# A change to a kernel

A Trainium2 kernel in Tile. Each change is traced through the code before it is run; then its result is given, and at the end why.

## The inputs

From the reference program:

~~~python
D_MODEL = 1024
BATCH = 1
SEQ = 1024
DEPTH = 1
MIX_WIDTH = D_MODEL
CONV_CH = MIX_WIDTH // 2
RWKV_CH = MIX_WIDTH - CONV_CH
RWKV_HEAD = 64
RWKV_HEADS = RWKV_CH // RWKV_HEAD
CONV_WIDTH = 31
LORA_W = 64
LORA_A = 64
LORA_G = 128
RWKV_PROJ = 3 * RWKV_CH + LORA_W + LORA_A + LORA_G
IN_PROJ = 2 * CONV_CH + RWKV_PROJ
RWKV_SPLITS = [RWKV_CH, 2 * RWKV_CH, 3 * RWKV_CH, 3 * RWKV_CH + LORA_W, 3 * RWKV_CH + LORA_W + LORA_A]
PEER_HEADS = 8
PEER_NKEYS = 128
PEER_EXPERTS = PEER_NKEYS * PEER_NKEYS
PEER_DQ = 256
PEER_TOPK = 16
PEER_CHUNK = 128
RMS_EPS = 1e-6
LN_EPS = 1e-5
GN_EPS = 64e-5
kernel_name = 'hymba_conv_rwkv7_peer_adaln_block'
F32 = jnp.float32
_drawn_inputs = setup_inputs
def setup_inputs(seed: int = 0) -> dict:
    key = jax.random.key(seed)
    ks = iter(jax.random.split(key, 32))
    def nrm(shape, scale):
        return scale * jax.random.normal(next(ks), shape, jnp.float32)
    def gain(shape):
        return 1.0 + nrm(shape, 0.02)
    L = DEPTH
    return {
        'x': nrm((BATCH, SEQ, D_MODEL), 1.0),
        'c': nrm((BATCH, D_MODEL), 1.0),
        'ada_w': nrm((L, D_MODEL, 6 * D_MODEL), D_MODEL ** -0.5),
        'ada_b': nrm((L, 6 * D_MODEL), 0.02),
        'norm_mix_g': gain((L, D_MODEL)),
        'w_in': nrm((L, D_MODEL, IN_PROJ), D_MODEL ** -0.5),
        'conv_dw_w': nrm((L, CONV_WIDTH, CONV_CH), CONV_WIDTH ** -0.5),
        'conv_dw_b': nrm((L, CONV_CH), 0.02),
        'conv_ln_w': gain((L, CONV_CH)),
        'conv_ln_b': nrm((L, CONV_CH), 0.02),
        'rwkv_mu': jax.random.uniform(next(ks), (L, RWKV_PROJ), jnp.float32),
        'rwkv_w0': jax.random.uniform(next(ks), (L, RWKV_CH), jnp.float32, -6.0, 1.0),
        'rwkv_w2': nrm((L, LORA_W, RWKV_CH), 0.5 * LORA_W ** -0.5),
        'rwkv_a0': nrm((L, RWKV_CH), 0.1),
        'rwkv_a2': nrm((L, LORA_A, RWKV_CH), 0.5 * LORA_A ** -0.5),
        'rwkv_g2': nrm((L, LORA_G, RWKV_CH), LORA_G ** -0.5),
        'rwkv_k_k': 0.85 + nrm((L, RWKV_CH), 0.02),
        'rwkv_k_a': gain((L, RWKV_CH)),
        'rwkv_r_k': nrm((L, RWKV_HEADS, RWKV_HEAD), 0.1),
        'rwkv_gn_w': gain((L, RWKV_CH)),
        'rwkv_gn_b': nrm((L, RWKV_CH), 0.02),
        'w_out': nrm((L, MIX_WIDTH, D_MODEL), MIX_WIDTH ** -0.5),
        'norm_ffn_g': gain((L, D_MODEL)),
        'peer_w_q': nrm((L, D_MODEL, PEER_HEADS * PEER_DQ), D_MODEL ** -0.5),
        'peer_sub_keys': nrm((L, PEER_HEADS, 2, PEER_NKEYS, PEER_DQ // 2), (PEER_DQ // 2) ** -0.5),
        'peer_u': nrm((L, PEER_EXPERTS, D_MODEL), D_MODEL ** -0.5),
        'peer_v': nrm((L, PEER_EXPERTS, D_MODEL), (PEER_HEADS * PEER_TOPK) ** -0.5),
        'final_g': gain((D_MODEL,)),
    }
def setup_inputs(seed=0):
    import zlib
    import numpy as np
    out = dict(_drawn_inputs(seed))
    spreads = {}
    factors = {'ada_b': 3.018,
     'norm_mix_g': 5.505,
     'conv_dw_b': 64.0,
     'conv_ln_w': 64.0,
     'conv_ln_b': 64.0,
     'rwkv_w2': 18.248,
     'rwkv_a0': 5.381,
     'rwkv_k_k': 24.2,
     'rwkv_k_a': 3.486,
     'rwkv_gn_w': 64.0,
     'rwkv_gn_b': 64.0,
     'norm_ffn_g': 64.0,
     'final_g': 9.455,
     'peer_w_q': 3.251,
     'peer_sub_keys': 3.223,
     'peer_u': 3.934,
     'peer_v': 3.241}
    for name, (base, spread) in spreads.items():
        noise = np.random.default_rng([zlib.crc32(name.encode()), seed]).standard_normal(out[name].shape)
        drawn = base * np.exp(spread * noise) if base else spread * noise
        out[name] = __import__('jax').numpy.asarray(drawn.astype(out[name].dtype))
    for name, factor in factors.items():
        out[name] = (out[name] * factor).astype(out[name].dtype)
    return out
~~~

## The kernel

This version passes the check below. Parts that the changes do not touch are left out, as marked.

~~~python
import math
from contextlib import ExitStack
import concourse.bass as bass
import concourse.tile as tile
from concourse import mybir
from concourse.masks import make_identity
from concourse._compat import with_exitstack
F32 = mybir.dt.float32
F32R = mybir.dt.float32r
I32 = mybir.dt.int32
U32 = mybir.dt.uint32
AF = mybir.ActivationFunctionType
ALU = mybir.AluOpType
AX = mybir.AxisListType
PSUM = bass.MemoryType.PSUM
DRAM = bass.MemoryType.DRAM
T = 1024
D = 1024
KB = D // 128
TAPS = 31
C = 64
NH = 8
TOPK = 16
def _groups():
    out, ends, n = [], [], 0
    for lo, hi in ((0, TOPK // 2), (TOPK // 2, TOPK)):
        for a in range(hi):
            b0, b1 = lo // (a + 1), hi // (a + 1)
            if b0 == b1:
                continue
            if out and len(ends) == (lo > 0) and out[-1][2:] == [b0, b1 - b0] and out[-1][0] + out[-1][1] == a:
                out[-1][1] += 1
            else:
                out.append([a, 1, b0, b1 - b0])
            n += b1 - b0
        ends.append(n)
    return out, ends
GROUPS, (NCAND8, NCAND) = _groups()
RMS_EPS = 1e-6
LN_EPS = 1e-5
GN_EPS = 64e-5
NEG = -3.0e38
ESCALE = -math.exp(-0.5)
COLS = {}
_o = 0
for _n, _w in (("c", 8), ("g_mix", 8), ("g_ffn", 8), ("g_fin", 8), ("mu", 14), ("dw_b", 4), ("ln_w", 4),
               ("ln_b", 4), ("k_k", 4), ("k_a", 4), ("r_k", 4), ("gn_w", 4), ("gn_b", 4), ("a0", 4),
               ("dw_w", 4 * TAPS), ("ada_b", 48)):
    COLS[_n] = (_o, _w)
    _o += _w
NCOL = _o
MACROS = [128, 128, 256, 256, 256]
GATHER = (0, 3, 6, 7)
GE = 4
RUN_EXPERTS = True
BIAS = {('use', 'DVE'): 0.0, ('useg', 'POOL'): 0.0, ('a', 'PE'): 0.0}
DoneDict = dict
ORDER = 'blcdaghy'
ROWS, PSA, CONV = 3, 2, 'vvgg'
HG = (2, 8)
AHEAD = {('fetch', None): 1000, ('use', None): 1000, ('useg', None): 1000, ('b', None): 2500, ('d', None): 2000,
         ('g', None): 2000, ('h', None): 2000, ('c', None): 1500, ('taps', None): 300}
FIRST = {'a': 3000, 'b': 2000, 'l': 1500, 'c': 500, 'd': 1000}
LEAD = 'xs'
HU = 2
SHARE = 4
GVP, GAP = 1.5, 1.5
class Op:
    __slots__ = ("eng", "fn", "a", "k", "outs", "ins", "dur", "lag", "dma")
    def __init__(self, eng, fn, a, k, outs, ins, dur, lag, dma=0.0):
        self.eng, self.fn, self.a, self.k, self.outs, self.ins = eng, fn, a, k, outs, ins
        self.dur, self.lag, self.dma = dur, lag, dma
class Wait:
    __slots__ = ("cond",)
    def __init__(self, cond):
        self.cond = cond
def _free(ap):
    n = 1
    for s in list(ap.shape)[1:]:
        n *= int(s)
    return n
def _isap(x):
    return isinstance(x, bass.AP)
class Eng:
    def __init__(self, name, eng):
        self._n, self._e = name, eng
    def __getattr__(self, m):
        fn = getattr(self._e, m)
        n = self._n
        def make(*a, **k):
            aps = [x for x in a if _isap(x)] + [x for x in k.values() if _isap(x)]
            out = k.get("out", a[0] if a else None)
            outs = [out.name]
            if n == "PE":
                mov = a[2] if len(a) > 2 else k["in_"]
                cols = _free(mov)
                st = a[1]
                cols = max(cols, _free(st))
                if m == "transpose" or (int(st.shape[0]) <= 64 and _free(st) <= 64):
                    dur = cols * 0.85
                elif mov.dtype == F32:
                    dur = cols * 1.68
                else:
                    dur = max(cols * 0.422, 107)
                lag = 330
            elif n == "ACT":
                dur = _free(out) / 1.2 + 93 + 92 * sum(_free(x) == 1 for x in aps if x is not out)
                if any(x.space == PSUM for x in aps):
                    dur -= 44
                lag = 100
            elif n == "DVE":
                f = _free(out)
                if m == "tensor_reduce":
                    f = _free(a[1])
                elif m in ("max", "max_index"):
                    f = _free(a[-1])
                if m == "reciprocal":
                    dur = f * 6.3 + 70
                elif m in ("tensor_scalar", "tensor_copy", "memset") and all(x.space != PSUM for x in aps):
                    dur = (f / 2 + 66) / 0.96
                else:
                    dur = (f + 66) / 0.96
                if m in ("tensor_scalar", "scalar_tensor_tensor"):
                    dur += 60 * sum(_free(x) == 1 for x in aps if x is not out)
                if "accum_out" in k or m == "tensor_tensor_reduce":
                    outs.append((k.get("accum_out") if "accum_out" in k else a[-1]).name)
                lag = 90
            else:
                f = _free(out)
                if m == "tensor_scalar":
                    dur = f * 2.5 + 260 + (295 if k.get("op1") else 0)
                elif m == "tensor_copy":
                    dur = f * 3.33 + 120
                else:
                    dur = f * 2.14 + 115
                lag = 100
            ins = [x.name for x in aps]
            return Op(n, fn, a, k, outs, ins, dur, lag)
        return make
class Issue:
    def __init__(self):
        self.free = {}
        self.wr = {}
        self.ac = {}
        self.rings = {}
        self.busy = [(0.0, 0.0)]
        self.heads = {}
        self.over = set()
        self.by = {}
        self.bias = {}
        self.ahead = {}
        self.chain, self.first = {}, {}
        self.lead, self.behind, self.last = {}, {}, None
        self.cur = None
    def tile(self, pool, shape, dt, name, tag, bufs):
        t = pool.tile(shape, dt, name=name, tag=tag, bufs=bufs)
        ring = self.rings.setdefault((id(pool), tag), [])
        if len(ring) >= bufs:
            old = ring.pop(0)
            self.wr[t.name] = self.ac.get(old, 0.0)
            self.by[t.name] = None
        ring.append(t.name)
        return t
    def start(self, op):
        s = self.free.get(op.eng, 0.0)
        for n in op.ins:
            if self.by.get(n) != op.eng:
                s = max(s, self.wr.get(n, 0.0))
        return s
# ... lines 170 to 206 left out
    def go(self, streams, until=None):
        until = until or (lambda: all(u in self.over for u in streams))
        heads = self.heads
        while not until():
            best, moved = None, False
            for st in streams:
                if st in self.over:
                    continue
                h = heads.get(st)
                while h is None or (isinstance(h, Wait) and h.cond()):
                    h = next(st, self)
                    moved = True
                    if h is self:
                        self.over.add(st)
                        break
                heads[st] = h
                if h is self or isinstance(h, Wait):
                    continue
                s = self.start(h) + self.bias.get((st, h.eng), 0.0)
                if best is None or s < best[0] - 1e-9:
                    best = (s, st)
            if best is None and moved:
                continue
            if best is None:
                assert until(), "streams wait for each other: " + " ".join(u.__name__ for u in streams if u not in self.over)
                break
# ... lines 233 to 236 left out
def block_kernel(ctx, tc, xT, cols, ada_w, w_in, w0, w2a2, g2, w_out, w_q, keysT, peer_uv, peer_uT, outT, dbg=None):
# ... lines 238 to 240 left out
    V, A, PE, G = Eng("DVE", nc.vector), Eng("ACT", nc.scalar), Eng("PE", nc.tensor), Eng("POOL", nc.gpsimd)
    def LD(out, in_):
        nb = _free(out) * 4 * int(out.shape[0])
        return Op("SP", nc.sync.dma_start, (out, in_), {}, [out.name], [in_.name, out.name], 60, 0, dma=nb / 360.0)
    def ST(out, in_):
        nb = _free(out) * 4 * int(out.shape[0])
        return Op("ACT", nc.scalar.dma_start, (out, in_), {}, [out.name], [in_.name, out.name], 60, 0, dma=nb / 360.0)
    def GA(out, src, idx):
        return Op("POOL", nc.gpsimd.indirect_dma_start, (),
                  dict(out=out, out_offset=None, in_=src, in_offset=bass.IndirectOffsetOnAxis(ap=idx, axis=0)),
                  [out.name], [idx.name, out.name], 1050, 0, dma=2920.0)
    const = ctx.enter_context(tc.tile_pool(name="const", bufs=1))
    gat = ctx.enter_context(tc.tile_pool(name="gat", bufs=1))
    dram = ctx.enter_context(tc.tile_pool(name="dram", bufs=1, space=DRAM))
    psumC = ctx.enter_context(tc.tile_pool(name="psumC", bufs=1, space=PSUM))
    sel = ctx.enter_context(tc.tile_pool(name="sel", bufs=1))
    first = ExitStack()
    const1 = first.enter_context(tc.tile_pool(name="const1", bufs=1))
    act = first.enter_context(tc.tile_pool(name="act", bufs=1))
    rw = first.enter_context(tc.tile_pool(name="rw", bufs=1))
    gts = first.enter_context(tc.tile_pool(name="gts", bufs=1))
    psum = first.enter_context(tc.tile_pool(name="psum", bufs=1, space=PSUM))
    psumD = first.enter_context(tc.tile_pool(name="psumD", bufs=1, space=PSUM))
    second = {}
    def tl(pool, shape, name, tag=None, bufs=1, dt=F32):
        return iss.tile(pool, shape, dt, name, tag or name, bufs)
    def pA():
        return tl(psum, [128, 512], "pA", bufs=PSA)
    def pB(shape=(128, 4, 128)):
        return tl(psum, list(shape), "pB", bufs=3)
    def pC():
        return tl(psumC, [128, 512], "pC", bufs=1)
    def pL():
        return tl(psum, [128, 512], "pL", bufs=1)
    def pD():
        return tl(psumD, [128, 512], "pD", bufs=1)
    def pO(n):
        return pC() if n % 2 else tl(second["psum"], [128, 512], "po", bufs=1)
    def dump(name, ap):
        if dbg is not None and name in dbg:
            nc.sync.dma_start(dbg[name], ap)
    NT = sum(MACROS) // 128
    GT_ = [i for i in range(NT) if i in GATHER]
    DT_ = [i for i in range(NT) if i not in GATHER]
    ND = len(DT_)
    NTD = 128 * ND
    WB = 4
    SB = 2
    XB = 3
    CB = {}
    done = DoneDict(x1=0, xblk=0, taps=0, s=0, sused=0, xs=0, yin=0, ymt=0, conv=0, B=0, ym=0, sel=0, ada=0, fetch=0, used=0, lock=0, G=0)
    def soonest(*ways):
        return min(ways, key=lambda w: iss.free.get(w[-2]._n, 0.0) + w[-1])[0]
    def lock():
        return Wait(lambda: not done["lock"])
    vec, gps = nc.vector, nc.gpsimd
    col = const.tile([128, NCOL], F32, name="col")
    nc.sync.dma_start(col, cols)
    def cv(name, i=0, n=None):
        o, w = COLS[name]
        return col[:, o + i:o + i + (w - i if n is None else n)]
    ident = const.tile([128, 128], F32, name="ident")
    make_identity(nc, ident)
    onesD = const.tile([128, 128], F32, name="onesD")
    vec.memset(onesD, 1.0 / D)
    onesC = const1.tile([128, 128], F32, name="onesC")
    vec.memset(onesC, 1.0 / 512)
    oneh = const1.tile([128, 128], F32, name="oneh")
# ... lines 309 to 311 left out
    oneh64 = const1.tile([128, 128], F32, name="oneh64")
    vec.tensor_scalar(oneh64, oneh, 1.0 / 64, None, op0=ALU.mult)
    def select(out, src, pattern, base, cm, op, fill=0.0):
        gps.affine_select(out=out, in_=src, pattern=pattern, base=base, channel_multiplier=cm,
                          compare_op=op, fill=fill)
    MID = C // 2 - 1
    tri = const1.tile([128, 2, 128], F32, name="tri")
    scr = iss.tile(gat, [128, 128], F32, "scr", "row", ROWS)
    scr2 = iss.tile(gat, [128, 128], F32, "scr2", "row", ROWS)
# ... lines 321 to 331 left out
    gmask = const1.tile([128, 2, C], F32, name="gmask")
# ... lines 333 to 339 left out
    idc = const1.tile([128, C], F32, name="idc")
    vec.tensor_copy(idc[0:64], ident[0:64, 0:64])
    vec.tensor_copy(idc[64:128], ident[64:128, 64:128])
    NLEV = int(math.log2(C))
    lmask = const1.tile([128, NLEV, C], I32, name="lmask")
    work = iss.tile(gat, [128, 4, C], I32, "work", "row", ROWS)
    pidx, sidx, m1, m2 = (work[:, k] for k in range(4))
    gps.iota(pidx, pattern=[[0, C]], base=0, channel_multiplier=1)
    gps.iota(sidx, pattern=[[1, C]], base=0, channel_multiplier=0)
    vec.tensor_scalar(pidx, pidx, C - 1, None, op0=ALU.bitwise_and)
    for k in range(NLEV):
        vec.tensor_scalar(m1, pidx, k, None, op0=ALU.arith_shift_right)
        vec.tensor_scalar(m2, sidx, k, 1, op0=ALU.arith_shift_right, op1=ALU.bitwise_or)
        vec.tensor_tensor(lmask[:, k, :], m1, m2, op=ALU.is_equal)
        vec.tensor_scalar(m2, sidx, k, None, op0=ALU.arith_shift_right)
        vec.tensor_tensor(m1, m1, m2, op=ALU.not_equal)
        vec.tensor_tensor(lmask[:, k, :], lmask[:, k, :], m1, op=ALU.mult)
    lmaskT = const1.tile([128, NLEV, C], I32, name="lmaskT")
    for k in range(NLEV):
        vec.tensor_scalar(m1, sidx, C - 1, k, op0=ALU.bitwise_and, op1=ALU.arith_shift_right)
        vec.tensor_scalar(m2, pidx, k, 1, op0=ALU.arith_shift_right, op1=ALU.bitwise_or)
        vec.tensor_tensor(lmaskT[:, k, :], m1, m2, op=ALU.is_equal)
        vec.tensor_scalar(m2, pidx, k, None, op0=ALU.arith_shift_right)
        vec.tensor_tensor(m1, m1, m2, op=ALU.not_equal)
        vec.tensor_tensor(lmaskT[:, k, :], lmaskT[:, k, :], m1, op=ALU.mult)
    iota = const.tile([128, 128], F32, name="iota")
    gps.iota(iota, pattern=[[1, 128]], base=0, channel_multiplier=0, allow_small_or_imprecise_dtypes=True)
    w0b = const1.tile([128, 512], F32, name="w0b")
    w2a2_sb = const1.tile([128, 512], F32, name="w2a2_sb")
    g2_sb = const1.tile([128, 512], F32, name="g2_sb")
    epsc = {}
    for i, e in enumerate((RMS_EPS, LN_EPS, GN_EPS)):
        epsc[e] = const.tile([128, 1], F32, name="eps%d" % i)
        vec.memset(epsc[e], e)
    onemu = const1.tile([128, 14], F32, name="onemu")
    vec.tensor_scalar(onemu, cv("mu"), -1.0, 1.0, op0=ALU.mult, op1=ALU.add)
    oneka = const1.tile([128, 4], F32, name="oneka")
# ... lines 377 to 379 left out
    sc_col = const1.tile([128, 8], F32, name="sc_col")
# ... lines 381 to 383 left out
    ones1 = const1.tile([128, 1], F32, name="ones1")
    vec.memset(ones1, 1.0)
    sc_bc = iss.tile(gat, [128, 8, 128], F32, "sc_bc", "u2", 1)
    vec.tensor_copy(sc_bc, sc_col.unsqueeze(2).to_broadcast([128, 8, 128]))
    modc = const.tile([128, 48], F32, name="modc")
    a_mix = const1.tile([128, 8], F32, name="a_mix")
    a_ffn = const.tile([128, 8], F32, name="a_ffn")
    SH1, SC1, GT1, SH2, SC2, GT2 = (modc[:, 8 * i:8 * i + 8] for i in range(6))
    carry = const1.tile([128, 14], F32, name="carry")
    vec.memset(carry, 0.0)
    halo = const1.tile([128, 4, TAPS - 1], F32, name="halo")
    vec.memset(halo, 0.0)
    S = const1.tile([128, 4, 64], F32, name="S")
    vec.memset(S, 0.0)
    def weights(src, wtag):
        wt = []
        for hf in range(2):
            wt.append(tl(act if wtag == "A" else sel, [128, 4, 128], "wt" + wtag, bufs=WB))
            yield LD(wt[hf], src[:, 4 * hf:4 * hf + 4])
        return lambda k: wt[k // 4][:, k % 4, :]
# ... lines 404 to 431 left out
    def rsqrt(out, t, x, eps):
        yield A.activation(out, x, AF.Abs_reciprocal_sqrt, bias=epsc[eps] if eps else 0.0)
        yield V.scalar_tensor_tensor(t, x, eps, out, op0=ALU.add, op1=ALU.mult)
        yield V.scalar_tensor_tensor(t, t, -0.5, out, op0=ALU.mult, op1=ALU.mult)
        yield V.scalar_tensor_tensor(out, t, 1.5, out, op0=ALU.add, op1=ALU.mult)
    def mods(x, acol, shcol, n, pool, tag, ps):
        yield from norm(x, n, pool, tag, ps)
        yield from affine(x, acol, shcol)
    def norm(x, n, pool, tag, ps, wide=None):
        if wide is not None:
            yield A.activation(wide, x, AF.Square)
        for k in range(KB):
            if wide is None:
                sq = tl(pool, [128, n], "sq" + tag)
                yield A.activation(sq, x[:, k, :], AF.Square)
            yield PE.matmul(ps[:, :n], onesD, sq if wide is None else wide[:, k, :], start=k == 0, stop=k == KB - 1)
        rs = tl(sel, [128, n], "rsC", tag="qT") if tag == "C" else tl(pool, [128, n], "rs" + tag)
        sq = tl(pool, [128, n], "sq" + tag)
        yield from rsqrt(rs, sq, ps[:, :n], RMS_EPS)
        kn = 1024 // n
        for k in range(0, KB, kn):
            yield V.tensor_tensor(x[:, k:k + kn, :], x[:, k:k + kn, :],
                                  rs.unsqueeze(1).to_broadcast([128, kn, n]), op=ALU.mult)
    def affine(x, acol, shcol):
        for k in range(KB):
            if shcol is not None:
                yield A.activation(x[:, k, :], x[:, k, :], AF.Identity, scale=acol[:, k:k + 1],
                                   bias=shcol[:, k:k + 1])
            else:
                yield A.activation(x[:, k, :], x[:, k, :], AF.Copy, scale=acol[:, k:k + 1])
    xT_v = xT.rearrange("(k p) t -> p k t", p=128)
    outT_v = outT.rearrange("(k p) t -> p k t", p=128)
    XS, YM, YIN, SC, SEL = {}, {}, {}, {}, {}
    def stream_a():
# ... lines 466 to 470 left out
        yield V.scalar_tensor_tensor(a_mix, SC1, 1.0, cv("g_mix"), op0=ALU.add, op1=ALU.mult)
        yield LD(w0b, w0.to_broadcast([128, 512]))
        yield LD(w2a2_sb, w2a2)
        yield LD(g2_sb, g2)
# ... lines 475 to 479 left out
        nt, i0 = n // 128, t0 // 128
# ... lines 481 to 490 left out
        def proj(b):
            wt = yield from weights(w_in[b], "A")
            ps = pA()
            for k in range(KB):
                yield PE.matmul(ps[:, :n], wt(k), u[:, k, :], start=k == 0, stop=k == KB - 1)
            return ps[:, :n]
# ... lines 497 to 520 left out
    def stream_l():
        t0 = 0
        for n in MACROS:
            yield from macro_l(t0, n)
            t0 += n
    def macro_l(t0, n):
        nt, i0 = n // 128, t0 // 128
# ... lines 528 to 536 left out
        yield A.copy(rs, ps)
        yield V.tensor_tensor(cb, cb, rs.unsqueeze(1).to_broadcast([128, 4, n]), op=ALU.subtract)
        ps = pL()[:, :n]
        for c in range(4):
# ... lines 541 to 544 left out
        yield from rsqrt(rs, sq, ps, LN_EPS)
        yield V.tensor_tensor(cb, cb, rs.unsqueeze(1).to_broadcast([128, 4, n]), op=ALU.mult)
        yield Wait(lambda: done["ymt"] >= i0 + nt)
        for c in range(4):
# ... lines 549 to 556 left out
    def taps_pe(yin, o, c, n):
        ps = pL()[:, :n]
        for j in range(TAPS):
            if j % 2 == 0:
                dg = tl(act, [128, 2, 128], "dg", tag=("sqL", "rsL")[j // 2 % 2])
            yield A.activation(dg[:, j % 2, :], ident, AF.Copy, scale=cv("dw_w", c * TAPS + j, 1))
            if j % 2 or j == TAPS - 1:
                for q in range(j - j % 2, j + 1):
                    yield PE.matmul(ps, dg[:, q % 2, :], yin[:, c, q:q + n], start=q == 0, stop=q == TAPS - 1)
        yield A.activation(o, ps, AF.Identity, bias=cv("dw_b", c, 1))
    def taps_pool(yin, o, c, n):
        yield A.activation(o, yin[:, c, 0:n], AF.Identity, scale=cv("dw_w", c * TAPS, 1), bias=cv("dw_b", c, 1))
        for j in range(1, TAPS):
            t = tl(act, [128, 256], "tap", bufs=2)[:, :n]
            yield A.activation(t, yin[:, c, j:j + n], AF.Copy, scale=cv("dw_w", c * TAPS + j, 1))
            yield G.tensor_tensor(o, o, t, op=ALU.add)
    def taps_dve(yin, o, c, n):
        yield V.tensor_scalar(o, yin[:, c, 0:n], cv("dw_w", c * TAPS, 1), cv("dw_b", c, 1),
                              op0=ALU.mult, op1=ALU.add)
        for j in range(1, TAPS):
            yield V.scalar_tensor_tensor(o, yin[:, c, j:j + n], cv("dw_w", c * TAPS + j, 1), o,
                                         op0=ALU.mult, op1=ALU.add)
    def stream_taps(kind):
        t0 = 0
        for n in MACROS:
            yield Wait(lambda: t0 in CB)
            for c in range(4):
                if CONV[c] == kind:
                    yin, cb = CB[t0]
                    yield from dict(p=taps_pe, g=taps_pool, v=taps_dve)[kind](yin, cb[:, c, :], c, n)
                    done["taps"] += n // 128
            t0 += n
    def stream_y():
        for i in range(NT):
            yield Wait(lambda: done["ym"] >= i - 2)
            YM[i] = tl(act, [128, 8, 128], "ym", bufs=3)
            done["ymt"] = i + 1
    def stream_b():
        for i in range(NT):
            yield from rwkv_tile(i)
            done["B"] = i + 1
    def rt(name, tag=None, shape=(128, 4, 128)):
        return tl(rw, list(shape), name, tag=tag)
    def have(i, n):
        m = sum(1 for k in range(len(MACROS)) if sum(MACROS[:k + 1]) <= 128 * i)
        return lambda: done["xblk"] >= sum(MACROS[:m]) // 128 * 14 + MACROS[m] // 128 * n
    def rwkv_tile(i):
# ... lines 604 to 612 left out
        yield V.tensor_tensor(z, pz, w0b, op=ALU.add)
# ... lines 614 to 616 left out
        yield A.activation(z, z, AF.Tanh, scale=0.5)
        yield V.tensor_scalar(z, z, 0.5, 0.5, op0=ALU.mult, op1=ALU.add)
# ... lines 619 to 621 left out
        P = rt("P", "P")
# ... lines 623 to 646 left out
        yield PE.matmul(pn, oneh, t1, start=True, stop=True)
# ... lines 648 to 657 left out
        yield A.activation(gs, gl, AF.Tanh, scale=0.5)
        yield V.tensor_scalar(gs, gs, 0.5, 0.5, op0=ALU.mult, op1=ALU.add)
        AR = rt("AR", shape=(128, 4, 2, 128))
        BK = rt("BK", shape=(128, 4, 2, 2, C))
        yield V.scalar_tensor_tensor(AR[:, :, 0, :], kk, -1.0, Px, op0=ALU.mult, op1=ALU.mult)
        yield V.tensor_mul(AR[:, :, 1, :], r, P)
        yield V.scalar_tensor_tensor(kk, a, 1.0, kk, op0=ALU.add, op1=ALU.mult)
# ... lines 665 to 668 left out
        MT = rt("MT", "z", (128, NH, C))
        L = rt("L", shape=(128, NH, C))
        GR = rt("GR", shape=(128, 2, NH, C))
        for c in range(2):
            for par in range(2):
# ... lines 674 to 682 left out
                yield V.tensor_tensor(L[bs, hs, :], pg[bs, :, 0, :],
                                      gmask[bs, 0:1, :].to_broadcast([64, 4, C]), op=ALU.mult)
                yield V.tensor_tensor(MT[ks, hs, :], pg[ks, :, 0, :],
                                      gmask[ks, 0:1, :].to_broadcast([64, 4, C]), op=ALU.mult)
                yield V.tensor_tensor(GR[:, c, hs, :], pg[:, :, 1, :],
                                      gmask[:, 1:2, :].to_broadcast([128, 4, C]), op=ALU.mult)
        UV = [rt("UV%d" % c, ("Pn", "Px")[c], (128, NH, 64)) for c in range(2)]
        def copies():
# ... lines 691 to 725 left out
        def some():
            for op in extra:
                if op is None:
                    return
                yield op
        Tc = rt("Tc", "a", (128, NH, C))
        yield V.tensor_copy(Tc, idc.unsqueeze(1).to_broadcast([128, NH, C]))
        halves = [slice(c * 64, c * 64 + 64) for c in range(2)]
        TT = rt("TT", shape=(128, NH, C))
        yield A.copy(TT, idc.unsqueeze(1).to_broadcast([128, NH, C]))
        def both(k, p, pT):
            yield V.copy_predicated(Tc, lmask[:, k:k + 1, :].to_broadcast([128, NH, C]), p)
            yield V.copy_predicated(TT, lmaskT[:, k:k + 1, :].to_broadcast([128, NH, C]), pT)
        for k in range(NLEV):
            p1 = pB((128, NH, C))
# ... lines 741 to 759 left out
        for op in extra:
            if op is not None:
                yield op
        At, Z = late["AZ"][:, 0], late["AZ"][:, 1].rearrange("p q (a i) -> p (q a) i", a=2)
# ... lines 764 to 771 left out
        WT = rt("WT", "k2")
# ... lines 773 to 785 left out
        for c in range(2):
            ct = slice(c * 64, c * 64 + 64)
            Sc = rt("Sc", shape=(128, 4, 64))
            yield V.tensor_tensor(Sc, S, pmid[:, :, c:c + 1].to_broadcast([128, 4, 64]), op=ALU.mult)
            for par in range(2):
                pu = pB((128, 4, 64))
# ... lines 792 to 805 left out
            yield V.tensor_tensor(Sc, Sc, psn, op=ALU.add)
            yield V.tensor_tensor(S, Sc, pend[:, :, c:c + 1].to_broadcast([128, 4, 64]), op=ALU.mult)
        pm = pB()
        yield PE.matmul(pm, oneh64, y, start=True, stop=True)
# ... lines 810 to 813 left out
        yield PE.matmul(pv, oneh64, sq, start=True, stop=True)
# ... lines 815 to 827 left out
    def stream_c():
        yield Wait(lambda: done["yin"])
        yield from ada_dve(range(4, 12), "C", pC, (sel, [128, 512], "adarow", "qT"))
        yield V.scalar_tensor_tensor(a_ffn, SC2, 1.0, cv("g_ffn"), op0=ALU.add, op1=ALU.mult)
        done["ada"] = 1
        t0 = 0
        for n in MACROS:
            yield from macro_c(t0, n)
            t0 += n
    def macro_c(t0, n):
        nt, i0 = n // 128, t0 // 128
        u2 = tl(sel, [128, 8, 256], "uC")[:, :, :n]
        yield LD(u2, xT_v[:, :, t0:t0 + n])
        yield Wait(lambda: done["conv"] >= i0 + nt)
        if not t0:
            for half in range(2):
                if half:
                    yield Wait(lambda: done["B"] >= i0 + nt)
                for b in range(8):
                    wt = tl(sel, [128, 4, 128], "wtC", bufs=WB)
                    yield LD(wt, w_out[b][:, 4 * half:4 * half + 4])
                    ps = pC()[:, :n]
                    for i in range(nt):
                        for k in range(4):
                            yield PE.matmul(ps[:, i * 128:(i + 1) * 128], wt[:, k, :], YM[i0 + i][:, 4 * half + k, :],
                                            start=k == 0, stop=k == 3)
                    yield V.scalar_tensor_tensor(u2[:, b, :], ps, GT1[:, b:b + 1], u2[:, b, :], op0=ALU.mult, op1=ALU.add)
        yield Wait(lambda: done["B"] >= i0 + nt)
        for b in range(8) if t0 else ():
            wt = yield from weights(w_out[b], "C")
            ps = pC()[:, :n]
            for i in range(nt):
                for k in range(KB):
                    yield PE.matmul(ps[:, i * 128:(i + 1) * 128], wt(k), YM[i0 + i][:, k, :],
                                    start=k == 0, stop=k == KB - 1)
            yield V.scalar_tensor_tensor(u2[:, b, :], ps, GT1[:, b:b + 1], u2[:, b, :], op0=ALU.mult, op1=ALU.add)
        for i in range(i0, i0 + nt):
            dump("ym%d" % (128 * i), YM[i])
        done["ym"] = i0 + nt
        st = []
        for i in range(nt):
            dump("x1%d" % (t0 + 128 * i), u2[:, :, i * 128:(i + 1) * 128])
            s = dict(x1d=tl(dram, [128, 8, 128], "x1d", bufs=NT))
            if i0 + i in GT_:
                s["u2d"] = tl(dram, [128, 1024], "u2d", bufs=NT)
            yield LD(s["x1d"], u2[:, :, i * 128:(i + 1) * 128])
            st.append(s)
        wide = tl(gat, [128, 2, 8, 128], "sqw2", tag="row", bufs=ROWS)[:, 0] if not t0 and n == 128 else None
        yield from norm(u2, n, sel, "C", pC(), wide)
        yield from affine(u2, a_ffn, SH2)
        for i in range(nt):
            SEL[i0 + i] = st[i]
        for h in range(NH):
            if h == HU:
                for i in range(nt):
                    if i0 + i in DT_:
                        m = DT_.index(i0 + i) * 128
                        yield LD(u2T[:, :, m:m + 128], u2[:, :, i * 128:(i + 1) * 128])
                        continue
                    for q in range(2):
                        ps = pC()
                        for k in range(4):
                            yield PE.transpose(ps[:, k * 128:(k + 1) * 128], u2[:, q * 4 + k, i * 128:(i + 1) * 128], ident)
                        uh = tl(sel, [128, 512], "uh", tag="qT")
                        yield A.copy(uh, ps)
                        yield LD(st[i]["u2d"][:, q * 512:(q + 1) * 512], uh)
                    st[i]["put"] = 1
            kt = tl(sel, [128, 2, 128], "kt")
            yield LD(kt, keysT[h])
            qT = tl(sel, [128, 2, 256], "qT")
            for j in range(2):
                wt = yield from weights(w_q[2 * h + j], "C")
                ps = pC()[:, :n]
                for k in range(KB):
                    yield PE.matmul(ps, wt(k), u2[:, k, :], start=k == 0, stop=k == KB - 1)
                yield A.copy(qT[:, j, :n], ps)
            for i in range(nt):
                ps = pC()
                for j in range(2):
                    yield PE.matmul(ps[:, j * 128:(j + 1) * 128], qT[:, j, i * 128:(i + 1) * 128], kt[:, j, :],
                                    start=True, stop=True)
                yield Wait(lambda: done["sused"] >= done["s"] - 1)
                s = SC[done["s"]] = tl(sel, [128, 2, 128], "s", bufs=2)
                yield A.copy(s, ps[:, 0:256].rearrange("p (j n) -> p j n", j=2))
                done["s"] += 1
    def stream_d():
        t0 = 0
        for n in MACROS:
            nt, i0 = n // 128, t0 // 128
            t0 += n
            yield Wait(lambda: i0 + nt - 1 in SEL)
            st = [SEL[i0 + i] for i in range(nt)]
            for s in st:
                s.update(sv=tl(sel, [128, NH, 2, TOPK], "sv", bufs=2),
                         si=tl(sel, [128, NH, 2, TOPK], "si", bufs=2, dt=U32))
            hg = HG[min(i0, len(HG) - 1)]
            for h0 in range(0, NH, hg):
                for h in range(h0, h0 + hg):
                    for i in range(nt):
                        k = done["sused"]
                        yield Wait(lambda: done["s"] > k)
                        s = SC.pop(k)
                        for j in range(2):
                            yield from top16(s[:, j, :], st[i]["sv"][:, h, j, :], st[i]["si"][:, h, j, :], 128, 128)
                        done["sused"] += 1
                for i in range(nt):
                    yield from select_experts(st[i], i0 + i, h0, hg)
            for i in range(nt):
                yield from selected(st[i], i0 + i)
                done["sel"] = i0 + i + 1
    def top16(src, vals, idxs, n8, n):
        yield V.max(vals[:, 0:8], src[:, 0:n8])
        yield V.max_index(idxs[:, 0:8], vals[:, 0:8], src[:, 0:n8])
        yield V.match_replace(src[:, 0:n8], vals[:, 0:8], src[:, 0:n8], NEG)
        yield V.max(vals[:, 8:16], src[:, 0:n])
        yield V.max_index(idxs[:, 8:16], vals[:, 8:16], src[:, 0:n])
    def select_experts(st, i, h0, hg):
        hs = slice(h0, h0 + hg)
        sv, si = st["sv"][:, hs], st["si"][:, hs]
        sf = tl(sel, [128, NH, 2, TOPK], "sf", tag="oh", bufs=2)[:, 0:hg]
        yield G.tensor_scalar(sf[:, :, 0, :], si[:, :, 0, :], 128.0, None, op0=ALU.mult)
        yield G.tensor_copy(sf[:, :, 1, :], si[:, :, 1, :])
        cand = tl(sel, [128, NH, NCAND], "cand")
        cidx = tl(sel, [128, NH, NCAND], "cidx")
        for eng, dst, src in ((V, cand, sv), (G, cidx, sf)):
            o = 0
            for a, na, b, nb in GROUPS:
                yield eng.tensor_tensor(dst[:, 0:hg, o:o + na * nb].rearrange("p h (a b) -> p h a b", b=nb),
                                        src[:, :, 0, a:a + na].unsqueeze(3).to_broadcast([128, hg, na, nb]),
                                        src[:, :, 1, b:b + nb].unsqueeze(2).to_broadcast([128, hg, na, nb]),
                                        op=ALU.add)
                o += na * nb
        best = tl(sel, [128, NH, TOPK], "best")
        pos = tl(sel, [128, NH, TOPK], "pos", dt=U32)
        pf = tl(sel, [128, NH, TOPK], "pf")
        ohs = []
        def lookup(h):
            yield G.tensor_copy(pf[:, h, :], pos[:, h, :])
            for q in range(2):
                ks = slice(8 * q, 8 * q + 8)
                nc_ = (NCAND8, NCAND)[q]
                oh = tl(sel, [128, 8, NCAND], "oh", bufs=2)[:, :, 0:nc_]
                yield V.tensor_tensor(oh, pf[:, h, ks].unsqueeze(2).to_broadcast([128, 8, nc_]),
                                      iota[:, 0:nc_].unsqueeze(1).to_broadcast([128, 8, nc_]), op=ALU.is_equal)
                yield G.tensor_tensor(oh, oh, cidx[:, h:h + 1, 0:nc_].to_broadcast([128, 8, nc_]), op=ALU.mult)
                ohs.append((pf[:, h, ks], oh))
        def looked_up():
            while ohs:
                o, oh = ohs.pop(0)
                yield V.tensor_reduce(o, oh, axis=AX.X, op=ALU.add)
        for h in range(hg):
            yield from top16(cand[:, h, :], best[:, h, :], pos[:, h, :], NCAND8, NCAND)
            yield from looked_up()
            yield from lookup(h)
        yield from looked_up()
        pool, nb = (gat, 3) if i in GT_ else (sel, 1)
        if not h0:
            if i in GT_ and RUN_EXPERTS:
                yield Wait(lambda: done["used"] >= 128 * (GT_.index(i) - 2))
            st["gate"] = tl(pool, [128, NH, TOPK], "gate", bufs=nb)
            st["idx"] = [tl(pool, [128, 2, TOPK], "idx%d" % q, bufs=nb, dt=I32) for q in range(4)]
            st["n"] = 0
        for h in range(0, hg, 2):
            yield G.tensor_copy(st["idx"][(h0 + h) // 2], pf[:, h:h + 2, :])
            st["n"] = 16 * (h0 + h + 2)
        gate = st["gate"][:, hs]
        best = best[:, 0:hg]
        yield V.tensor_tensor(gate, best, best[:, :, 0:1].to_broadcast([128, hg, TOPK]), op=ALU.subtract)
        yield A.activation(gate, gate, AF.Exp)
        gsum = tl(sel, [128, NH, 1], "gsum")[:, 0:hg]
        yield V.tensor_reduce(gsum, gate, axis=AX.X, op=ALU.add)
        yield V.reciprocal(gsum, gsum)
        yield V.tensor_tensor(gate, gate, gsum.to_broadcast([128, hg, TOPK]), op=ALU.mult)
        st["gates"] = 16 * (h0 + hg)
    def selected(st, i):
        for q in range(4):
            dump("idx%d_%d" % (128 * i, q), st["idx"][q])
        dump("gate%d" % (128 * i), st["gate"])
        if i in GT_:
            return
        gate = st["gate"]
        yield Wait(lambda: done["G"] >= DT_.index(i) - SB + 1)
        st["selT"] = tl(gts, [128, 3, 128], "selT", bufs=SB)
        ia = tl(sel, [128, 2, 128], "ia", tag="oh", bufs=2, dt=I32)
        for q in range(4):
            idx = st["idx"][q].rearrange("p h k -> p (h k)")
            qs = slice(32 * q, 32 * q + 32)
            yield V.tensor_scalar(ia[:, 0, qs], idx, 7, None, op0=ALU.arith_shift_right)
            yield V.tensor_scalar(ia[:, 1, qs], idx, 127, None, op0=ALU.bitwise_and)
        fa = tl(sel, [128, 2, 128], "fa", tag="oh", bufs=2)
        yield G.tensor_copy(fa, ia)
        yield lock()
        done["lock"] = 1
        ps = pD()
        for j in range(2):
            yield PE.transpose(ps[:, j * 128:(j + 1) * 128], fa[:, j, :], ident)
        yield PE.transpose(ps[:, 256:384], gate.rearrange("p h k -> p (h k)"), ident)
        yield A.copy(st["selT"], ps[:, 0:384].rearrange("p (j t) -> p j t", j=3))
        done["lock"] = 0
    ONE = []
    none = dict(made=[0, 0], used=[0, 0])
    def stream_g():
        for m, i in enumerate(DT_):
            yield Wait(lambda: done["sel"] > i)
            selT = SEL[i]["selT"]
            for ch in range(8):
                late = int(done["yin"] == NT)
                qs = 4 if late else 2
                for t in range(16 * ch, 16 * ch + 16, qs):
                    yield Wait(lambda: none["used"][late] >= none["made"][late] - 1)
                    none["made"][late] += 1
                    if late:
                        b = tl(act, [128, 4, 128], "oneb2", tag="wtA", bufs=WB)
                        a = tl(act, [128, 4, 128], "onea2", tag="wtA", bufs=WB)
                    else:
                        b = tl(gts, [128, 2, 128], "oneb", bufs=2)
                        a = tl(gts, [128, 2, 128], "onea", bufs=2)
                    ea = soonest((G, 875 * qs), (V, 256 * qs * GVP))
                    eb = soonest((G, 580 * qs + 875 * qs * (ea is G)), (A, 445 * qs * GAP),
                                 (V, (195 * qs + 256 * qs * (ea is V)) * GVP))
                    for r in range(qs):
                        yield ea.tensor_scalar(a[:, r, :], iota, selT[:, 0, t + r:t + r + 1],
                                               selT[:, 2, t + r:t + r + 1], op0=ALU.is_equal, op1=ALU.mult)
                        if eb is A:
                            yield A.activation(b[:, r, :], iota, AF.Abs, scale=-1.0, bias=selT[:, 1, t + r:t + r + 1])
                        else:
                            yield eb.tensor_scalar(b[:, r, :], iota, selT[:, 1, t + r:t + r + 1], None,
                                                   op0=ALU.is_equal)
                    if eb is A:
                        yield A.activation(b, b, AF.Relu, scale=-1.0, bias=1.0)
                    for r in range(qs):
                        ONE.append((a, b, r, late, r == qs - 1))
            done["G"] = m + 1
    def gates_at(half, e0, e1, n):
        w = 4 * ND * 16
        return Gd[half, :, e0 * w:e1 * w].rearrange("p (g c a) -> p g c a", c=4 * ND, a=16 * n)
    def gates_of(c):
        half, c = divmod(c, 4 * ND)
        for e0, e1, n in ((0, 128, 8),) if not half else ((0, 4, 4), (4, 124, 8), (124, 128, 4)):
            yield gates_at(half, e0, e1, n)[:, :, c, :], e0, e1
    def stream_h():
        for m in range(ND):
            for ch in range(8):
                late = done["yin"] == NT
                if late and ch % 2:
                    stg = tl(act, [128, 128, 16], "stg2", tag="uA")
                else:
                    stg = tl(gts, [128, 128, 16], "stg")
                for q0 in range(0, 16, 4):
                    yield Wait(lambda: len(ONE) >= 4)
                    if late:
                        ps = pA()
                    else:
                        yield lock()
                        done["lock"] = 1
                        ps = pD()
                    ps = ps.rearrange("p (q i) -> p q i", q=4)
                    for q in range(4):
                        a, b, r, kind, end = ONE.pop(0)
                        yield PE.matmul(ps[:, q, :], b[:, r, :], a[:, r, :], start=True, stop=True)
                        none["used"][kind] += end
                    yield A.copy(stg[:, :, q0:q0 + 4].rearrange("p i t -> p t i"), ps)
                    if not late:
                        done["lock"] = 0
                for out, i0, i1 in gates_of(m * 8 + ch):
                    yield ST(out, stg[:, i0:i1, :].rearrange("p (g i) t -> p g (i t)", g=int(out.shape[1])))
    ROW, DOT, USED, U2, UP, X1, FIN = {}, {}, set(), {}, {}, {}, set()
    ENDS = []
    claim = dict(over=0)
    OWN = {}
    def stream_fetch():
        ring = []
        def place():
            return Wait(lambda: len(ring) < ROWS or ring[-ROWS]())
        for m, i in enumerate(GT_):
            for j in range(128):
                n = m * 128 + j
                yield place()
                yield Wait(lambda: i in SEL and SEL[i].get("n", 0) > j)
                ROW[n] = tl(gat, [128, 2048], "row", bufs=ROWS)
                OWN[n] = int(not claim["over"] and n * SHARE % 16 < SHARE)
                ring.append(lambda n=n: n in USED)
                yield GA(ROW[n], peer_uv, SEL[i]["idx"][j // 32][:, j // 16 % 2, j % 16:j % 16 + 1])
                done["fetch"] = n + 1
            if not second:
                yield place()
                X1[m] = tl(gat, [128, 2, 8, 128], "x1", tag="row", bufs=ROWS)
                ring.append(lambda m=m: m in FIN)
                yield LD(X1[m][:, 0], SEL[i]["x1d"])
            done["x1"] = m + 1
    def stream_use():
        for m, i in enumerate(GT_):
            yield Wait(lambda: done["fetch"] > m * 128 and SEL[i].get("put"))
            U2[m] = tl(gat, [128, 1024], "u2")
            yield LD(U2[m], SEL[i]["u2d"])
            for n in range(m * 128, (m + 1) * 128):
                yield Wait(lambda: done["fetch"] > n)
                if OWN[n]:
                    continue
                if second and m not in UP:
                    UP[m] = tl(second["psum"], [128, 1024], "up")
                    yield A.copy(UP[m], U2[m])
                hj = tl(gat, [128, 1], "hj", bufs=2 * ROWS)
                row = ROW[n][:, 0:1024]
                yield V.tensor_tensor_reduce(row, row, UP.get(m, U2[m]), 1.0, 0.0, ALU.mult, ALU.add, hj)
                DOT[n] = hj
            yield Wait(lambda: all(OWN[n] != 1 for n in range(m * 128, (m + 1) * 128)))
    def stream_useg():
        for n in range(128 * len(GT_)):
            yield Wait(lambda: done["fetch"] > n and n // 128 in U2)
            if not OWN[n]:
                continue
            hj = tl(gat, [128, 1], "hj", bufs=2 * ROWS)
            row = ROW[n][:, 0:1024]
            yield G.tensor_tensor(row, row, U2[n // 128], op=ALU.mult)
            yield A.activation(row, row, AF.Copy, accum_out=hj)
            DOT[n] = hj
            OWN[n] = 2
    def stream_add():
        for m, i in enumerate(GT_):
            acc = None
            for j in range(128):
                n = m * 128 + j
                yield Wait(lambda: n in DOT and SEL[i].get("gates", 0) > j)
                if not j:
                    gate = SEL[i]["gate"].rearrange("p h k -> p (h k)")
                hj = DOT.pop(n)
                row = ROW.pop(n)[:, 1024:2048]
                yield A.activation(hj, hj, AF.Gelu)
                yield A.activation(hj, hj, AF.Copy, scale=gate[:, j:j + 1])
                old, inp = acc, second and j < 127
                if acc is None or inp != acc[1]:
                    acc = (tl(second["psum"], [128, 1024], "ap") if inp else second["acc"]() if second and m % 2 else tl(gat, [128, 1024], "acc"), inp)
                if j:
# ... lines 1162 to 1206 left out
    by = dict(b=stream_b, d=stream_d, c=stream_c, a=stream_a, l=stream_l, y=stream_y, g=stream_g, h=stream_h)
    st = {k: by[k]() for k in ORDER if RUN_EXPERTS or k not in "gh"}
# ... lines 1209 to 1232 left out
    dn = second["sbuf"] = ctx.enter_context(tc.tile_pool(name="dn", bufs=1))
    psum2 = second["psum"] = ctx.enter_context(tc.tile_pool(name="psum2", bufs=1, space=PSUM))
    NE = 128
    NO = NE // GE * 8
    d = dict(W=0, V=0, H=0, P=0, M=0, C=0, O=0, S=0)
    W_, V_, C_, PH, PO, GT = {}, {}, {}, {}, {}, {}
    HC = 4 * ND
# ... lines 1240 to 1245 left out
    def dt_(tag):
        if tag in new:
            return new.pop(tag)
        shape, bufs, dt = kinds[tag]
        return tl(dn, shape, tag, bufs=bufs, dt=dt)
# ... lines 1251 to 1307 left out
    def stream_dg():
        hc = 4 * ND
        for m in range(NE // 4 + 1):
            half = 1 - m % 2
            e0, e1 = max(4 * (m - 1), 0), min(4 * (m + 1), NE)
            yield Wait(lambda: d["M"] >= 4 * (m - 2))
            gt = dt_("gt")[:, 0:hc * 16 * (e1 - e0)]
            gt = gt.rearrange("p (c j t) -> p c j t", c=hc, t=16)
            yield LD(gt.rearrange("p c j t -> p (c j t)"), gates_at(half, e0, e1, e1 - e0)[:, 0].rearrange("p c a -> p (c a)"))
            for e in range(e0, e1):
                GT[e, half] = gt[:, :, e - e0, :]
            d["G"] = m + 1
# ... lines 1320 to 1336 left out
    def stream_end():
        left = [m for m in range(len(GT_)) if m not in X1]
        for n, m in enumerate(left):
            yield Wait(lambda: ENDS and st["c"] in iss.over and d["H"] >= NE - 28 * (len(left) - 1 - n))
            yield from tile_end()
# ... lines 1342 to 1384 left out
_ARGS = ["xT", "cols", "ada_w", "w_in", "w0", "w2a2", "g2", "w_out", "w_q", "keysT", "peer_uv", "peer_uT"]
# ... lines 1386 to 1388 left out
    def colv(a, n):
        return a.reshape(n, 128).T
# ... lines 1391 to 1393 left out
    def blocks(w):
        return w.reshape(8, 128, -1, 128).transpose(2, 1, 0, 3)
# ... lines 1396 to 1419 left out
def kernel(**inputs):
# ... lines 1421 to 1425 left out
    for name, a in layout(inputs).items():
        arrays[f"in_{name}_dram"] = a
        args.append(nc.dram_tensor(f"in_{name}_dram", a.shape, mybir.dt.from_np(a.dtype), kind="ExternalInput").ap())
    args.append(nc.dram_tensor("out_0_dram", (D, T), F32, kind="ExternalOutput").ap())
# ... lines 1430 to 1434 left out
~~~

## The check

Each version is built for the chip and then run in the instruction-level simulator with its race detector on. The run must end, and the outputs must be finite and agree with the reference within bounds. A version can fail by a data race, a semaphore race, a deadlock, NaN or inf, wrong values, a read of memory that it has not written, or a refusal by the build. The simulator fills memory that was never written with NaN and refuses most reads of bytes that still belong to an earlier tile. Tile gives a tile its slot at its first write; tiles of one tag take their slots in the order in which the code first writes them, while other ready work may be reordered; a deadlock over slots is found when the kernel is built.

## Change 1, to the kernel above

~~~diff
--- before.py
+++ after.py
@@ -57,7 +57,7 @@
 DoneDict = dict
 ORDER = 'blcdaghy'
 ROWS, PSA, CONV = 3, 2, 'vvgg'
-HG = (2, 8)
+HG = (2, 4)
 AHEAD = {('fetch', None): 1000, ('use', None): 1000, ('useg', None): 1000, ('b', None): 2500, ('d', None): 2000,
          ('g', None): 2000, ('h', None): 2000, ('c', None): 1500, ('taps', None): 300}
 FIRST = {'a': 3000, 'b': 2000, 'l': 1500, 'c': 500, 'd': 1000}
@@ -932,9 +932,9 @@
                         done["sused"] += 1
                 for i in range(nt):
                     yield from select_experts(st[i], i0 + i, h0, hg)
-            for i in range(nt):
-                yield from selected(st[i], i0 + i)
-                done["sel"] = i0 + i + 1
+                    if h0 + hg == NH:
+                        yield from selected(st[i], i0 + i)
+                        done["sel"] = i0 + i + 1
     def top16(src, vals, idxs, n8, n):
         yield V.max(vals[:, 0:8], src[:, 0:n8])
         yield V.max_index(idxs[:, 0:8], vals[:, 0:8], src[:, 0:n8])
@@ -1043,16 +1043,15 @@
                         b = tl(gts, [128, 2, 128], "oneb", bufs=2)
                         a = tl(gts, [128, 2, 128], "onea", bufs=2)
                     ea = soonest((G, 875 * qs), (V, 256 * qs * GVP))
-                    eb = soonest((G, 580 * qs + 875 * qs * (ea is G)), (A, 445 * qs * GAP),
-                                 (V, (195 * qs + 256 * qs * (ea is V)) * GVP))
+                    eb = soonest((A, 445 * qs * GAP), (V, (140 * qs + 70 + 256 * qs * (ea is V)) * GVP))
+                    if eb is V:
+                        yield V.tensor_tensor(b, iota.unsqueeze(1).to_broadcast([128, qs, 128]),
+                                              selT[:, 1, t:t + qs].unsqueeze(2).to_broadcast([128, qs, 128]), op=ALU.is_equal)
                     for r in range(qs):
                         yield ea.tensor_scalar(a[:, r, :], iota, selT[:, 0, t + r:t + r + 1],
                                                selT[:, 2, t + r:t + r + 1], op0=ALU.is_equal, op1=ALU.mult)
                         if eb is A:
                             yield A.activation(b[:, r, :], iota, AF.Abs, scale=-1.0, bias=selT[:, 1, t + r:t + r + 1])
-                        else:
-                            yield eb.tensor_scalar(b[:, r, :], iota, selT[:, 1, t + r:t + r + 1], None,
-                                                   op0=ALU.is_equal)
                     if eb is A:
                         yield A.activation(b, b, AF.Relu, scale=-1.0, bias=1.0)
                     for r in range(qs):
~~~

### Trace

1. The diff, hunk by hunk.
 - Hunk 1: `HG = (2, 8)` becomes `(2, 4)`. This sets `hg` in `stream_d`, and with it how often `select_experts` runs per tile and the slices `hs`, `[:, 0:hg]` and `idx[(h0 + h) // 2]`. Tags that `select_experts` touches in `sel`: sv, si and sf/oh (2 slots each), cand, cidx, best, pos, pf, gsum, gate, idx0..idx3 (1 slot each unless noted); in `gat`: gate and idx (3 slots).
 - Hunk 2: `selected` and `done["sel"]` move inside the per-tile loop, under `if h0 + hg == NH`. Touches selT, ia/fa (tag oh), pD and the lock.
 - Hunk 3: the GPSIMD choice for `eb` goes. On the DVE, one `tensor_tensor` over `[128, qs, 128]` replaces qs `tensor_scalar` calls. Touches oneb/onea, or tag wtA when late, plus iota and selT.

2. Hunk 1, the loop counts. MACROS 128,128,256,256,256 give i0 = 0,1,2,4,6 and nt = 1,1,2,2,2. `HG[min(i0, len(HG) - 1)]` gives 2 for i0=0 and 4 for all others. So macro 0 runs h0 = 0,2,4,6, as before. Macros 1 to 4 now run h0 = 0,4, where before they ran h0 = 0 only. With GATHER = (0,3,6,7), DT_ = [1,2,4,5]. The macros hold tiles [0], [1], [2,3], [4,5], [6,7].

3. Shapes at h0=4, hg=4: `sv = st["sv"][:, 4:8]`, `gate = st["gate"][:, 4:8]`, and idx written at (4+0)//2=2 and (4+2)//2=3. Every idx tile and every half of the gate is written before `selected`, which runs only when 4+4 == 8. For macro 0 the condition holds at h0=6. No index leaves its tile.

4. Does splitting the heads in two leave the single-slot tags orderable? First macro 1 (tile 1 alone). select(1,h0=0) writes best, then gate1[0:4] from it; select(1,h0=4) takes a new best once the old one has been read. Gate1 is still its own tile, since `if not h0:` creates it once. No later tile's gate is asked for between the halves, so the chain runs forward.

5. Macro 2, tiles 2 and 3. `pool, nb = (gat, 3) if i in GT_ else (sel, 1)` puts gate2 in `sel` and gate3 in `gat`. Order: select(2,0), select(3,0), select(2,4), selected(2), select(3,4), selected(3). Gate3's first write needs a slot among three in `gat`, where only gate0 precedes it. It does not touch gate2's slot. best(3,0) is read by gate3's subtract and so released, and best(2,4) can follow. This closes.

6. Macro 3, tiles 4 and 5, both in DT_, both with gate and idx in `sel` at bufs=1. The code order is now select(4,0), select(5,0), select(4,4), selected(4), select(5,4), selected(5).
 - select(4,0): `V.tensor_tensor(gate, best, ...)` first-writes gate4, rows 0:4; idx4[0] and idx4[1] are written.
 - select(5,0): `st["gate"] = tl(pool, ..., bufs=nb)` makes gate5, of the same one-slot tag. Its first write is the subtract that reads best(5,0). That write needs gate4's slot back.
 - gate4 is still used in select(4,4), which writes rows 4:8, and in selected(4), where `PE.transpose(ps[:, 256:384], gate...)` reads it. Its release follows all of those.

7. Can reordering save it, by running select(4,4) ahead of gate5's write? The rows 4:8 of gate4 come from `V.tensor_tensor(gate, best, best[...])` with best(4,4). Tag best has one slot (`tl(sel, [128, NH, TOPK], "best")`, bufs=1). best(4,4) is made after best(5,0), and tiles of a tag are first written in code order. So best(4,4) needs best(5,0) released. best(5,0)'s last reader is gate5's subtract. The ring is: gate5 write → gate4 release → gate4[4:8] write → best(4,4) → best(5,0) release → gate5 write. Every edge is a data or slot dependency, and no engine or order choice breaks it.

8. A second ring through idx. `G.tensor_copy(st["idx"][0], pf[:, 0:2, :])` for tile 5 needs idx4[0]'s slot, whose last reader is `V.tensor_scalar(ia[:, 0, qs], idx, 7, ...)` in selected(4). Its ia has tag oh, behind the oh tiles of select(4,4), which need pf(4,4). Tag pf also has one slot and waits for pf(5,0), whose reader is that same idx5[0] copy. It closes in the same way.

9. Why does the version before not meet this, given that it also makes gate5 before selected(4)? There hg=8, so select(4,0) finishes gate4 whole and idx4 whole. What is left of gate4 is selected(4)'s reads. These need ia, of tag oh, behind select(5,0)'s oh tiles, and those need only cand, cidx, pos and pf of tile 5, none of which depends on gate5 or idx5. best(5,0) and pf(5,0) have no successor of their tag before selected(4). So selected(4) can be scheduled ahead of gate5's write. The ring appears only because select(4,4) needs slots held for tile 5.

10. Does any `Wait` keep stream d from reaching that code? Macro 3 waits on `i0 + nt - 1 in SEL`, on `done["s"] > k`, and, inside `selected`, on `done["G"] >= DT_.index(4) - SB + 1` = 1 (2 for tile 5) and on `lock()`. The "used" wait is for GT_ tiles only. These are issue-time conditions; they do not alter the order of tiles within the tags gate, best, idx, pf and oh, which stream d alone writes.

11. Hunk 2 otherwise: `done["sel"]` still rises tile by tile after selT's copy is issued, and the lock is taken and dropped as before.

12. Hunk 3: `iota.unsqueeze(1)` and `selT[:, 1, t:t + qs].unsqueeze(2)` both broadcast to `[128, qs, 128]`, equal to b's shape (qs 2 or 4). Both are fp32 SBUF tensors with all 128 partitions, legal on the DVE; the Trainium skill's caution on inputs starting in different quadrants does not apply, as both start at partition 0. With `eb is V`, b is written whole before its matmul; with A, both activations remain. No value is left out. The elided streams do not bear on tags gate, best, idx and pf in `select_experts`, which is printed whole.

13. Weighing: hunks 2 and 3 raise nothing certain. Hunk 1 creates a closed ring over the one-slot gate and best tags (and idx and pf) at macro 3, on every schedule. It should be found while the kernel is built, before any value is computed. The forecast is a slot deadlock.

Verdict before the run: it deadlocks (chance of passing: 4 in 100).

### Result

The version deadlocked.

~~~text
DeadlockException: Deadlock detected!
Tile gate_14426 (needed by I-14472, InstTensorTensor from kernel.py::180) is waiting for a slot of tag 'gate' (without tag= or offset=, a tile's tag is its name) of pool 'sel' (bufs=1); all of that tag's slots are held by gate_13944.
Tile idx0_14427 (needed by I-14454, InstTensorCopy from kernel.py::180) is waiting for a slot of tag 'idx0' (without tag= or offset=, a tile's tag is its name) of pool 'sel' (bufs=1); all of that tag's slots are held by idx0_13945.
Tile idx1_14428 (needed by I-14459, InstTensorCopy from kernel.py::180) is waiting for a slot of tag 'idx1' (without tag= or offset=, a tile's tag is its name) of pool 'sel' (bufs=1); all of that tag's slots are held by idx1_13946.
Tile x1_26127 (needed by I-26128, InstDMACopy from kernel.py::180) is waiting for a slot of tag 'uC' of pool 'sel' (bufs=1); all of that tag's slots are held by uC_15254.
Tile best_15343 (needed by I-15346, InstMax from kernel.py::180) is waiting for a slot of tag 'best' (without tag= or offset=, a tile's tag is its name) of pool 'sel' (bufs=1); all of that tag's slots are held by best_14035.
Tile cand_15624 (needed by I-15634, InstTensorTensor from kernel.py::180) is waiting for a slot of tag 'cand' (without tag= or offset=, a tile's tag is its name) of pool 'sel' (bufs=1); all of that tag's slots are held by cand_15314.
Tile sv_16115 (needed by I-16270, InstMax from kernel.py::180) is waiting for a slot of tag 'sv' (without tag= or offset=, a tile's tag is its name) of pool 'sel' (bufs=2); all of that tag's slots are held by sv_12512, sv_16113.
Tile kt_16802 (needed by I-16803, InstDMACopy from kernel.py::180) is waiting for a slot of tag 'kt' (without tag= or offset=, a tile's tag is its name) of pool 'sel' (bufs=1); all of that tag's slots are held by kt_16600.
[cut]
~~~

## Trying a fix

Steps 6 to 8 found it: gate_14426, idx0_14427 and idx1_14428 are tile 5's, gate_13944, idx0_13945 and idx1_13946 tile 4's; best_15343 waits behind best_14035. The message is cut. A second slot per gate and idx in `sel` opens both rings; halving cand and cidx pays.

~~~diff
--- before.py
+++ after.py
@@ -948,6 +948,6 @@
         yield G.tensor_scalar(sf[:, :, 0, :], si[:, :, 0, :], 128.0, None, op0=ALU.mult)
         yield G.tensor_copy(sf[:, :, 1, :], si[:, :, 1, :])
-        cand = tl(sel, [128, NH, NCAND], "cand")
-        cidx = tl(sel, [128, NH, NCAND], "cidx")
+        cand = tl(sel, [128, max(HG), NCAND], "cand")
+        cidx = tl(sel, [128, max(HG), NCAND], "cidx")
         for eng, dst, src in ((V, cand, sv), (G, cidx, sf)):
             o = 0
@@ -981,5 +981,5 @@
             yield from lookup(h)
         yield from looked_up()
-        pool, nb = (gat, 3) if i in GT_ else (sel, 1)
+        pool, nb = (gat, 3) if i in GT_ else (sel, 2)
         if not h0:
             if i in GT_ and RUN_EXPERTS:
~~~

Tile 5's gate and idx no longer need tile 4's slots, so best and pf pass on to the second half. The extra slots cost 512 + 4 * 128 = 1024 bytes per partition; with NCAND = 50, four heads instead of eight save 2 * 800 = 1600. Only `[:, 0:hg]` and rows below hg are used. Left-out lines may share those tags and cancel the saving, or a later ring may show; both seem less likely than a pass. Chance of passing: 83 in 100.

The patched version passed the check.

The run confirms that hunks 1 to 3 pass together once `gate` and `idx0` to `idx3` have two slots in `sel`; the patched version was not run on a chip. The patch cures the fault for the check and gives up no part of the change, only 1024 bytes per partition of slots. The second slots were not tried without the smaller `cand` and `cidx`, so nothing shows that the smaller tiles were needed or what the left-out lines make of the saving.

## Why change 1 failed

The deciding rule, from the check's text, is that tiles of one tag are first written in the order in which the code writes them, so reordering cannot let tile 4's second half overtake tile 5's first.

Before the change, one pass of `select_experts` per tile protected these lines from macro 1 on. Macro 0 already ran several passes, but it holds a single tile.

On a chip. The build stops while the instructions are being ordered, so no program exists and nothing reaches a chip.

The trace in hindsight. The forecast was right. Steps 6 and 7 decided it and hold, and the pass of the patched version agrees with them.

Step 8 is false in "whose last reader is `V.tensor_scalar(ia[:, 0, qs], idx, 7, ...)`": the `bitwise_and` with 127 into `ia[:, 1, qs]` reads idx after it. It is also false in "whose reader is that same idx5[0] copy": with `hg` 4, pf(5,0) feeds two copies, idx5[0] and idx5[1]. The idx ring survives both corrections.

Step 9's "need only cand, cidx, pos and pf" leaves out best(5,0), which `max_index` reads to make `pos`. Its conclusion holds.

No deciding step rested on left-out lines.

To carry over. When a change splits a per-tile pass into several passes interleaved over tiles, check every tag that has fewer slots than tiles that must live across passes at once against the scratch tags that the next tile's pass takes in between. Follow first writes in code order for a ring.
